# Hybrid attention and recurrent block with routed experts and final normalisation

A Trainium2 kernel in raw Bass, and a series of changes to it. Each change is traced through the code, then its result is given.

Five engine programs run side by side and are ordered by counting semaphores. `walk` takes 17 token tiles through the projection, attention, recurrent and routing stages, with the "A" stages one tile behind the "P" stages. The expert phase then loops over 32 experts and their blocks of 128 rows: the pool gathers rows from `h2_d` into `xg`, the PE transposes them through `b0` and `b1`, the vector engine copies them to `xT`, and the `w_g` and `w_u` products go through `b2` and `b7`. The scalar and vector engines form `aT`, the PE accumulates the `w_d` product in `b56`, the scalar engine copies that to `yrow`, and the pool scatters `yrow` to `rows_d` one block late. Here `xg` and `yrow` are the earlier buffers `xr` and `mix` under new names, and a last loop combines two rows per token and normalises.

## The inputs

The reference program's inputs, by name, type and shape:

~~~text
x_prompt: float32 [1, 2048, 1024]
x_sample: float32 [1, 64, 1024]
c_prompt: float32 [1, 1024]
c_sample: float32 [1, 1024]
cache_win_k: float32 [1, 1, 128, 2, 64]
cache_win_v: float32 [1, 1, 128, 2, 64]
state_conv: float32 [1, 1, 3, 1024]
state_C: float32 [1, 1, 4, 128, 128]
state_n: float32 [1, 1, 4, 128]
state_m: float32 [1, 1, 4]
w_ada: float32 [1, 1024, 6144]
b_ada: float32 [1, 6144]
g_norm_mix: float32 [1, 1024]
g_norm_ffn: float32 [1, 1024]
w_in: float32 [1, 1024, 2824]
attn_sinks: float32 [1, 8]
conv_w: float32 [1, 4, 1024]
conv_b: float32 [1, 1024]
b_igate: float32 [1, 4]
b_fgate: float32 [1, 4]
g_mhnorm: float32 [1, 512]
w_out: float32 [1, 1024, 1024]
w_router_group: float32 [1, 1024, 4]
b_router_group: float32 [1, 4]
w_router_expert: float32 [1, 1024, 32]
b_router_expert: float32 [1, 32]
w_exp_gate: float32 [1, 32, 1024, 512]
w_exp_up: float32 [1, 32, 1024, 512]
w_exp_down: float32 [1, 32, 512, 1024]
g_final: float32 [1024]
~~~

## The kernel

This version passes the check below. Parts that the changes do not touch are left out, as marked.

~~~python
from contextlib import ExitStack
import concourse.bass as bass
from concourse import mybir
F32 = mybir.dt.float32
I32 = mybir.dt.int32
U32 = mybir.dt.uint32
ALU = mybir.AluOpType
ACT = mybir.ActivationFunctionType
AX = mybir.AxisListType
P = 128
D = 1024
KT = D // P
SEQ, DEC, PAST = 2048, 64, 4096
NPT = SEQ // P
NT = NPT + 1
SAMPLE = NT - 1
CHUNK = 64
HD = 64
NH, NKV = 8, 2
G = NH // NKV
ROT = HD // 4
MH, MD = 4, 128
CW = 4
NG, EPG = 4, 8
NE = NG * EPG
FE = D // 2
FT = FE // P
CAP = NT
NB = NE * CAP
SLOTS = NB * P
TRASH = 2 * NT * P
EPS = 1e-6
BIG = 1e30
Q0, K0, C0, VM0, I0, F0, O0, DIN = 0, 512, 768, 1792, 2304, 2308, 2312, 2824
NADA = 6 * D // 512
STEPS = {"dve": 96, "act": 14, "pool": 6}
ORDER = ["A_qk", "P_q", "A_prep", "A_gate", "P_kv", "A_kr", "P_qk0", "A_s0", "P_qk1", "A_w", "A_p0",
# ... lines 38 to 40 left out
    def __init__(self, eng, s):
        self.eng, self.s, self.base, self.n = eng, s, 0, 0
    def __call__(self, ins):
        self.n += 1
        ins.then_inc(self.s, 1)
        self.eng.wait_ge(self.s, self.base + self.n)
def iteration(stages, t, par):
    for name in ORDER:
        f = stages.get(name)
        tile = t + {"P": 0, "A": -1, "N": 1}[name[0]]
        if f is None or isinstance(tile, int) and not 0 <= tile < NT:
            continue
        f(tile, par if name[0] == "P" else 1 - par)
def walk(eng, stages, steps=None, per_turn=0):
    if "N_norm" in stages:
        stages["N_norm"](0, 0)
    iteration(stages, 0, 0)
    iteration(stages, 1, 1)
    turns = NPT // 2 - 2
    start = steps.n if steps else 0
    with eng.Fori(0, turns) as i:
        if steps:
            steps.base, steps.n = i * per_turn, start
        iteration(stages, 2 * i + 2, 0)
        iteration(stages, 2 * i + 3, 1)
    if steps:
        if steps.n - start != per_turn:
            raise ValueError(f"{steps.s}: {steps.n - start} steps in a turn, not {per_turn}")
        steps.base, steps.n = 0, start + turns * per_turn
    iteration(stages, NPT - 2, 0)
    iteration(stages, NPT - 1, 1)
    iteration(stages, NPT, 0)
    iteration(stages, NT, 1)
def upto(v):
    return min(v, NT) if isinstance(v, int) else v
def build(nc, a, o):
    with ExitStack() as ctx:
        def sb(name, shape, dt=F32):
            return ctx.enter_context(nc.sbuf_tensor(name, shape, dt))
        def dram(name, shape):
            return nc.dram_tensor(name, shape, F32, kind="Internal").ap()
        S, spare = {}, {}
        def sem(name):
            if name not in S:
                S[name] = ctx.enter_context(nc.semaphore(name))
            return S[name]
        def wait(eng, name, val):
            if not isinstance(val, int) or val > 0:
                eng.wait_ge(sem(name), val)
        def apart(eng):
            if eng not in spare:
                spare[eng] = eng.alloc_register(f"spare{len(spare)}")
                eng.reg_mov(spare[eng], 0)
            eng.reg_add(spare[eng], spare[eng], 0)
# ... lines 95 to 104 left out
        WE = KT * FE
# ... lines 106 to 190 left out
        lists = smf[:, 0:5 * P].rearrange("p (a b) -> p a b", a=5)
        xg, xT, aT, eT, yrow = xr, hT, qT, wT, mix
        f_r = [[big[:, (4 * i + j) * D:(4 * i + j + 1) * D] for j in range(4)] for i in range(2)]
        f_g = [sb("f_g0", [P, 2]), sb("f_g1", [P, 2])]
        b0 = ctx.enter_context(nc.psum_tensor("b0", [P, 512], F32))
        b1 = ctx.enter_context(nc.psum_tensor("b1", [P, 512], F32))
        b2 = ctx.enter_context(nc.psum_tensor("b2", [P, 512], F32))
        b34 = ctx.enter_context(nc.psum_tensor("b34", [P, 1024], F32))
        b56 = ctx.enter_context(nc.psum_tensor("b56", [P, 1024], F32))
        b7 = ctx.enter_context(nc.psum_tensor("b7", [P, 512], F32))
        def row(ap):
            return ap.rearrange("(a n) -> a n", a=1)
        def rows(t):
            return slice(t * P, t * P + P) if isinstance(t, int) else bass.ds(t * P, P)
        def one(t):
            return slice(t, t + 1) if isinstance(t, int) else bass.ds(t, 1)
        def prev(t, p, own, sample):
            return sample if isinstance(t, int) and t in (0, SAMPLE) else own[1 - p]
        def head2(bank, h):
            at = (h // 2) * 512 + (h % 2) * (MD + 1)
            return bank[:, at:at + MD + 1]
        ctx.enter_context(nc.allow_non_contiguous_dma(reason="a few small columns"))
        block = ctx.enter_context(nc.Block())
        @block.sync
        def _(sp):
            def move(name, to, frm):
                sp.dma_start(to, frm).then_inc(sem(name), 16)
# ... lines 218 to 267 left out
            def modrow(to, s_, m, name="rows_in"):
                move(name, to[:], mods_d[s_:s_ + 1, m * D:(m + 1) * D].broadcast_to([P, D]))
# ... lines 270 to 272 left out
            def load_x(t, p):
                if isinstance(t, int) and t == 0:
                    return
                wait(sp, "g_n1", t)
                wait(sp, "g_pt1", t - 1)
                move("x_in", smf, a["x"][rows(t), :])
            def load_rope(t, p):
                wait(sp, "rope_ok", t)
                move("rope_in", rope_t[:], a["rope"][rows(t), :])
            def load_xr(t, p):
                wait(sp, "st_done", 32 * t)
                move("xr_in", xr[:], a["x"][rows(t), :])
# ... lines 285 to 296 left out
            def states(t, p):
                if isinstance(t, int) and t in (NPT - 1, SAMPLE):
                    s_ = "p" if t < NPT else "s"
                    wait(sp, "state_ok", 1 + (t == SAMPLE))
                    move("state_out", o[f"C_{s_}"].rearrange("h v k -> v h k"), kw[:])
                    move("state_out", o[f"n_{s_}"].rearrange("h k -> k h"), (C_p, C_s)[t == SAMPLE][:, :, MD])
                    move("state_out", o[f"m_{s_}"].rearrange("(n a) -> n a", a=1), m_st[p][:])
            def stores(t, p):
                wait(sp, "h2", t + 1)
                move("st_done", x1_d[rows(t), :], xr[:])
                move("st_done", h2_d[rows(t), :], mix[:])
                if isinstance(t, int) and t == NPT - 1:
                    modrow(row_gate, 1, 2)
                    modrow(row_s2, 1, 3)
                    modrow(row_g2, 1, 4)
            walk(sp, {"N_norm": load_x, "P_q": load_rope, "A_gate": load_xr, "A_kr": windows,
                      "A_s1": states, "A_route": stores})
            def weights(e, k):
                for j, name in enumerate(("w_g", "w_u", "w_d")):
                    src = a[name][e] if isinstance(e, int) else a[name][bass.ds(e, 1), :, :]
                    pat = "(p k) n -> p (k n)" if isinstance(e, int) else "a (p k) n -> p (a k n)"
                    move(f"we_in{k}", we[k][j], src.rearrange(pat, p=P))
# ... lines 319 to 334 left out
            with sp.Fori(0, NE // 2 - 1) as i:
                for k in range(2):
                    used = sp.value_load(cnt_i[0:1, 1, bass.ds(2 * i + k + 1, 1)], min_val=0, max_val=NB)
                    sp.wait_ge(sem("dn"), used)
                    weights(2 * i + k + 2, k)
            blocks = sp.value_load(cnt_i[0:1, 2, 0:1], min_val=0, max_val=NB)
            sp.wait_ge(sem("dn"), blocks)
            sp.wait_ge(sem("row_st"), 16 * blocks + 16)
            def out_tile(t, k, half):
                n = DEC if isinstance(t, int) and t == SAMPLE else P
# ... lines 345 to 352 left out
            def y_store(t, k, half):
                sp.wait_ge(sem("y_ok"), t + 1)
                if isinstance(t, int) and t == SAMPLE:
                    move(f"y_out{k}", o["y_s"], f_r[k][3][0:DEC, :])
                else:
                    move(f"y_out{k}", o["y_p"][rows(t), :], f_r[k][3][:])
# ... lines 359 to 369 left out
            wait(sp, "y_out0", 16 * (NPT // 2 + 1))
            wait(sp, "y_out1", 16 * (NPT // 2))
            wait(sp, "kv_out", 16 * 4)
            wait(sp, "win_out", 16 * 4)
            wait(sp, "state_out", 16 * 6)
            sp.wait_ge(sem("st_done"), 32 * NT)
        @block.gpsimd
        def _(pool):
            st = Steps(pool, sem("pool_step"))
            def rotate(t, p):
                wait(pool, "rope_in", 16 * (t + 1))
                wait(pool, "c_q", t + 1)
                wait(pool, "c_kv", t + 1)
                qk = qkv[:, 0:10, :]
                cos = rope_t[:, 0:ROT].rearrange("p (a c) -> p a c", a=1).broadcast_to([P, 10, ROT])
                msin = rope_t[:, ROT:ROT + 8].rearrange("p (a c) -> p a c", a=1).broadcast_to([P, 10, 8])
                sin = rope_t[:, ROT + 8:2 * ROT].rearrange("p (a c) -> p a c", a=1).broadcast_to([P, 10, 8])
                pool.tensor_tensor(rt[:, 0, :, :], qk[:, :, 0:ROT], cos, ALU.mult)
                pool.tensor_tensor(rt[:, 1, :, 0:8], qk[:, :, 8:16], msin, ALU.mult)
                st(pool.tensor_tensor(rt[:, 1, :, 8:16], qk[:, :, 0:8], sin, ALU.mult))
                pool.tensor_tensor(qk[:, :, 0:ROT], rt[:, 0, :, :], rt[:, 1, :, :], ALU.add).then_inc(sem("rope_ok"), 1)
                wait(pool, "g_pv1", t)
                apart(pool)
                pool.tensor_copy(vk[p][:], qkv[:, 10:12, :]).then_inc(sem("vk_ok"), 1)
            def scatter(t, p):
                wait(pool, "scat", 32 * t)
                apart(pool)
                wait(pool, "dst_ok", t + 1)
                st(pool.tensor_copy(tok_s[:, 0:1], tokid[:, one(t)]))
                apart(pool)
                st(pool.tensor_scalar(tok_s[:, 1:2], tok_s[:, 0:1], float(NT * P), 0.0, ALU.add, ALU.add))
                apart(pool)
                for k in range(2):
                    pool.indirect_dma_start(list_d, bass.IndirectOffsetOnAxis(ap=dst[:, k:k + 1], axis=0),
                                            tok_s[:, k:k + 1], None).then_inc(sem("scat"), 16)
            wait(pool, "list_init", 16 * 5)
            wait(pool, "const_in", 16 * 21)
            walk(pool, {"A_qk": rotate, "A_route": scatter}, st, STEPS["pool"])
            st(pool.tensor_copy(sidx[:], sidx_f[:]))
            wait(pool, "yrow_ok", 1)
            wait(pool, "idx_ok", 1)
            wait(pool, "cnt_ok", 1)
            wait(pool, "st_done", 32 * NT)
            with pool.Fori(0, NE) as e:
                n = pool.value_load(cnt_i[0:1, 0, bass.ds(e, 1)], min_val=1, max_val=CAP)
                g0 = pool.value_load(cnt_i[0:1, 1, bass.ds(e, 1)], min_val=0, max_val=NB)
                with pool.Fori(0, n) as b:
                    wait(pool, "gath", 16 * (g0 + b))
                    apart(pool)
                    pool.wait_ge(sem("g_x1"), g0 + b)
                    pool.tensor_copy(idx[:], idx_all[:, bass.ds(e * CAP + b, 1)]).then_inc(sem("idx1"), 1)
                    wait(pool, "idx1", g0 + b + 1)
                    apart(pool)
                    pool.indirect_dma_start(xg[:], None, h2_d, bass.IndirectOffsetOnAxis(ap=idx[:], axis=0)).then_inc(sem("gath"), 16)
                    wait(pool, "ye", g0 + b)
                    apart(pool)
                    pool.indirect_dma_start(rows_d, bass.IndirectOffsetOnAxis(ap=sidx[:], axis=0), yrow[:], None).then_inc(sem("row_st"), 16)
                    wait(pool, "row_st", 16 * (g0 + b + 1))
                    apart(pool)
                    pool.tensor_copy(sidx[:], sidx_all[:, bass.ds(e * CAP + b, 1)]).then_inc(sem("sidx1"), 1)
                    pool.wait_ge(sem("sidx1"), g0 + b + 1)
            blocks = pool.value_load(cnt_i[0:1, 2, 0:1], min_val=0, max_val=NB)
            wait(pool, "ye", blocks)
            apart(pool)
            pool.indirect_dma_start(rows_d, bass.IndirectOffsetOnAxis(ap=sidx[:], axis=0), yrow[:], None).then_inc(sem("row_st"), 16)
        @block.scalar
        def _(act):
            st = Steps(act, sem("act_step"))
            A = nc.scalar.activation
            copy = ACT.Copy
            act.preload_act_table_set("natural_log_exp_and_others")
            wait(act, "c_in", 16)
            A(cs[:], cc[:], ACT.Exp, scale=-1.0).then_inc(sem("c_exp"), 1)
            def norm(t, p):
                wait(act, "x_in", 16 * (t + 1))
                wait(act, "g_inter", upto(t - 1))
                wait(act, "c_num", t - 1)
                st(A(yf, smf, ACT.Square, accum_out=nr[:, 0:1]))
                st(A(nr[:, 1:2], nr[:, 0:1], ACT.Ln, bias=eps_c[:, 0:1], scale=1.0 / D))
                st(A(nr[:, 2:3], nr[:, 1:2], ACT.Exp, scale=-0.5))
                A(smf, smf, copy, scale=nr[:, 2:3]).then_inc(sem("xn_ok"), 1)
            def evac_q(t, p):
                wait(act, "g_q", t + 1)
                wait(act, "g_tk", t)
                wait(act, "vk_ok", t)
                if isinstance(t, int) and t == SAMPLE:
                    wait(act, "kv_out", 32)
                A(qkv[:, 0:8, :].rearrange("p a b -> p (a b)"), b2[:], copy).then_inc(sem("c_q"), 1)
            def evac_kv(t, p):
                wait(act, "g_kv", t + 1)
                A(qkv[:, 8:12, :].rearrange("p a b -> p (a b)"), b0[:, 0:256], copy).then_inc(sem("c_kv"), 1)
            def evac_c(i, bank):
                def f(t, p):
                    wait(act, f"g_qk{i}", t + 1)
                    wait(act, "conv_ok", t)
                    A(cT[:, 4 * i:4 * i + 4, CW - 1:], bank[:].rearrange("p (a b) -> p a b", a=4), copy)\
                        .then_inc(sem(f"c_qk{i}"), 1)
                return f
            def evac_vm(t, p):
                wait(act, "g_vm", t + 1)
                wait(act, "g_delta", t)
                A(vmo[:, :, 0:MD], b1[:].rearrange("p (a b) -> p a b", a=MH), copy).then_inc(sem("c_vm"), 1)
            def evac_o(t, p):
                wait(act, "g_o", t + 1)
                wait(act, "mixed_h", t)
                A(og[:].rearrange("p a b -> p (a b)"), b2[:], ACT.Exp, scale=-1.0).then_inc(sem("c_o"), 1)
            def prep(t, p):
                wait(act, "conv_y", t + 1)
                wait(act, "g_n1", upto(t + 2))
                A(smf, yf, ACT.Exp, scale=-1.0).then_inc(sem("silu_e"), 1)
# ... lines 480 to 497 left out
            def probs(j):
                def f(t, p):
                    wait(act, f"smax{j}", t + 1)
                    for g in range(G):
                        A(sm[:, g, :], sm[:, g, :], ACT.Exp, bias=at4[:, 1, g:g + 1], scale=HD ** -0.5,
                          accum_out=at4[:, 2, g:g + 1])
                    A(at4[:, 3, :], at4[:, 3, :], ACT.Exp).then_inc(sem(f"probs{j}"), 1)
                return f
            def w_exp(t, p):
                wait(act, "w_arg", t + 1)
                for h in range(MH):
                    last = A(wT[:, h, :], wT[:, h, :], ACT.Exp, bias=cols[:, h:h + 1])
                last.then_inc(sem("w_exp"), 1)
            def turn(j):
                def f(t, p):
                    wait(act, f"g_pt{j}", t + 1)
                    A(pT[:, 1, :, :], b34[:, 512:1024].rearrange("p (a b) -> p a b", a=4), copy).then_inc(sem(f"c_pta{j}"), 1)
                return f
            def inter(t, p):
                wait(act, "g_inter", t + 1)
                wait(act, "g_negm", t + 1)
                for h in range(MH):
                    last = A(num[:, h, :], head2(b34, h), copy, scale=cols[:, 64 + h:65 + h])
                last.then_inc(sem("c_inter"), 1)
# ... lines 522 to 530 left out
            def mixT(t, p):
                wait(act, "g_mx0", t + 1)
                A(mT[:, 0:4, :], b2[:].rearrange("p (a b) -> p a b", a=4), copy).then_inc(sem("c_mx0"), 1)
                wait(act, "g_mx1", t + 1)
                A(mT[:, 4:8, :], b0[:].rearrange("p (a b) -> p a b", a=4), copy).then_inc(sem("c_mx1"), 1)
            def proj(t, p):
                wait(act, "x1_ok", t + 1)
                st(A(yf, xr[:], ACT.Square, accum_out=nr[:, 4:5]))
                st(A(nr[:, 5:6], nr[:, 4:5], ACT.Ln, bias=eps_c[:, 0:1], scale=1.0 / D))
                A(nr[:, 6:7], nr[:, 5:6], ACT.Exp, scale=-0.5).then_inc(sem("rstd2"), 1)
            def route(t, p):
                for i, bank in ((0, b0), (1, b1)):
                    wait(act, f"g_hT{i}", t + 1)
                    A(mT[:, 4 * i:4 * i + 4, :], bank[:].rearrange("p (a b) -> p a b", a=4), copy).then_inc(sem(f"c_hT{i}"), 1)
                wait(act, "g_max", t + 1)
                A(rc[:, 4:8], lg8[:, 0:NG], ACT.Exp, bias=rc[:, 0:1], accum_out=rc[:, 1:2]).then_inc(sem("g_exp"), 1)
                wait(act, "e_dif", t + 1)
                A(rc[:, 10:11], rc[:, 9:10], ACT.Exp).then_inc(sem("e_exp"), 1)
            wait(act, "const_in", 16 * 21)
            wait(act, "init_ok", 1)
            walk(act, {"N_norm": norm, "P_q": evac_q, "P_kv": evac_kv, "P_qk0": evac_c(0, b1), "P_qk1": evac_c(1, b2),
                       "P_vm": evac_vm, "P_o": evac_o, "A_prep": prep, "A_gate": gate, "A_kr": kr,
                       "A_s0": probs(0), "A_s1": probs(1), "A_w": w_exp, "A_p0": turn(0), "A_p1": turn(1),
# ... lines 554 to 556 left out
            with act.Fori(0, NE) as e:
                n = act.value_load(cnt_i[0:1, 0, bass.ds(e, 1)], min_val=1, max_val=CAP)
                g0 = act.value_load(cnt_i[0:1, 1, bass.ds(e, 1)], min_val=0, max_val=NB)
                with act.Fori(0, n) as b:
                    for j in range(FT):
                        act.wait_ge(sem("gu"), FT * (g0 + b) + j + 1)
                        A(eT[:, j, :], (b2, b7)[j % 2][:, 0:P], ACT.Exp, scale=-1.0)\
                            .then_inc(sem("ge"), 1)
                    act.wait_ge(sem("dn"), g0 + b + 1)
                    act.wait_ge(sem("row_st"), 16 * (g0 + b + 1))
                    A(yrow[:], b56[:], copy).then_inc(sem("ye"), 1)
            def last_norm(t, k, n=P):
                act.wait_ge(sem("f_x"), t + 1)
                st(A(f_r[k][3][0:n, :], f_r[k][2][0:n, :], ACT.Square, accum_out=nr[0:n, 0:1]))
                st(A(nr[0:n, 1:2], nr[0:n, 0:1], ACT.Ln, bias=eps_c[0:n, 0:1], scale=1.0 / D))
                A(nr[0:n, 2:3], nr[0:n, 1:2], ACT.Exp, scale=-0.5).then_inc(sem("f_rs"), 1)
# ... lines 573 to 580 left out
        def _(pe):
            mm = nc.tensor.matmul
            def tr(out, in_, n=P):
                return nc.tensor.transpose(out, in_, ident[0:n, 0:n])
# ... lines 585 to 595 left out
            def norm(t, p):
# ... lines 597 to 605 left out
                last.then_inc(sem("g_n1"), 1)
            def rowgroup(name, bank, c0, n, free, extra=0):
                def f(t, p):
                    wait(pe, "c_n1", t + 1)
                    wait(pe, free, t - 1 if extra else t + 1)
                    for k in range(KT):
                        last = mm(bank[:, 0:n], hT[:, k, :], w_in[:, k, c0:c0 + n], start=k == 0, stop=k == KT - 1)
                    last.then_inc(sem(name), 1)
                return f
            def colgroup(i, bank, free, extra):
                def f(t, p):
                    wait(pe, "c_n1", t + 1)
                    wait(pe, free, t - 1 if extra else t + 1)
                    for c in range(4):
                        for k in range(KT):
                            at = C0 + (4 * i + c) * P
                            last = mm(bank[:, c * P:(c + 1) * P], w_in[:, k, at:at + P], hT[:, k, :],
                                      start=k == 0, stop=k == KT - 1)
                    last.then_inc(sem(f"g_qk{i}"), 1)
                return f
            def gates(t, p):
                wait(pe, "c_kv", t + 1)
                for i, at in ((0, I0), (1, F0)):
                    for k in range(KT):
                        last = mm(b0[0:MH, i * P:(i + 1) * P], w_in[:, k, at:at + MH], hT[:, k, :], start=k == 0, stop=k == KT - 1)
                last.then_inc(sem("g_gates"), 1)
            def qk(t, p):
# ... lines 633 to 640 left out
            def gate(t, p):
                wait(pe, "diag_ok", t + 1)
                wait(pe, "att1", t)
                mm(b7[:], negones[:], md, start=True, stop=True).then_inc(sem("g_negm"), 1)
                wait(pe, "stk_ok", t + 1)
                tr(b34[:, 640:768], stk[:])
                mm(b34[:, 768:768 + MH], ones[0:MH, :], dd[:], start=True, stop=True).then_inc(sem("g_cols"), 1)
# ... lines 648 to 671 left out
            def intra(t, p):
                wait(pe, "c_T", t + 1)
                wait(pe, "c_kw", t + 1)
                for h in range(MH):
                    last = mm(head2(b56, h), wT[:, h, :], vmo[:, h, :], start=True, stop=True)
                last.then_inc(sem("g_intra"), 1)
            def pv(j):
                def f(t, p):
# ... lines 680 to 688 left out
                    for g in range(G):
                        at = j * 256 + g * HD
                        mm(b7[:, at:at + HD], pT[:, 0, g, :], vp[:, j, :], start=True, stop=False)
                        last = mm(b7[:, at:at + HD], pT[:, 1, g, :], vk[p][:, j, :], start=False, stop=True)
                    last.then_inc(sem(f"g_pv{j}"), 1)
                return f
            def inter(t, p):
                C = C_s if isinstance(t, int) and t == SAMPLE else C_p
# ... lines 697 to 708 left out
            def mixT(t, p):
# ... lines 710 to 712 left out
                for k in range(4):
                    last = tr(b2[:, k * P:(k + 1) * P], mix[:, k:D:KT])
                last.then_inc(sem("g_mx0"), 1)
                wait(pe, "c_n0", upto(t + 3))
                wait(pe, "c_gates", upto(t + 2))
                for k in range(4):
                    last = tr(b0[:, k * P:(k + 1) * P], mix[:, 4 + k:D:KT])
                last.then_inc(sem("g_mx1"), 1)
            def proj(t, p):
                wait(pe, "c_mx1", t + 1)
                wait(pe, "c_n1", upto(t + 3))
                wait(pe, "c_vm", upto(t + 2))
                for i, bank in ((0, b1), (1, b2)):
                    for k in range(KT):
                        last = mm(bank[:], mT[:, k, :], w_out[:, k, i * 512:(i + 1) * 512], start=k == 0, stop=k == KT - 1)
                    last.then_inc(sem(f"g_pr{i}"), 1)
            def route(t, p):
                wait(pe, "h2", t + 1)
                for i, bank in ((0, b0), (1, b1)):
                    for k in range(4):
                        last = tr(bank[:, k * P:(k + 1) * P], mix[:, 4 * i + k:D:KT])
                    last.then_inc(sem(f"g_hT{i}"), 1)
                wait(pe, "c_hT1", t + 1)
                for k in range(KT):
                    last = mm(b2[:, 0:NG + NE], mT[:, k, :], w_r[:, k, :], start=k == 0, stop=k == KT - 1)
                last.then_inc(sem("g_lg"), 1)
                wait(pe, "M_ok", t + 1)
                mm(b2[:, 64:64 + NE], lower[:], oh[:, 2, :], start=True, stop=False)
                mm(b2[:, 64:64 + NE], ones[:], Msum[:], start=False, stop=True).then_inc(sem("g_rank"), 1)
            wait(pe, "win_in", 16 * KT)
            wait(pe, "wout_in", 16)
            walk(pe, {"N_norm": norm, "P_q": rowgroup("g_q", b2, Q0, 512, "c_rank", 1),
                      "P_kv": rowgroup("g_kv", b0, K0, 256, "c_hT0", 1),
                      "P_qk0": colgroup(0, b1, "c_hT1", 1), "P_qk1": colgroup(1, b2, "c_q", 0),
                      "P_gates": gates, "P_vm": rowgroup("g_vm", b1, VM0, 512, "c_qk0"),
                      "P_o": rowgroup("g_o", b2, O0, 512, "c_qk1"), "A_qk": qk, "A_gate": gate, "A_kr": kr,
                      "A_s0": scores(0), "A_s1": scores(1), "A_w": intra, "A_p0": pv(0), "A_p1": pv(1),
                      "A_inter": inter, "A_mixT": mixT, "A_proj": proj, "A_route": route})
            wait(pe, "Msum_ok", NT)
            wait(pe, "c_rank", NT)
            mm(b2[:, 0:NE], ones[:], Msum[:], start=True, stop=True).then_inc(sem("g_cnt"), 1)
            wait(pe, "lists_in", 16 * 5)
            for j in range(5):
                n = min(P, NB - j * P)
                last = tr(b34[:, j * P:j * P + n], lists[0:n, j, :], n)
            last.then_inc(sem("g_lists"), 1)
            wait(pe, "cnt_ok", 1)
            wait(pe, "idx_ok", 1)
            def expert(e, k, i):
                w_g, w_u, w_d = we[k]
                w_g = w_g.rearrange("p (k m j) -> p k m j", k=KT, j=FT)
                w_u = w_u.rearrange("p (k m j) -> p k m j", k=KT, j=FT)
                w_d = w_d.rearrange("p (j n) -> p j n", j=FT)
                n = pe.value_load(cnt_i[0:1, 0, bass.ds(e, 1)], min_val=1, max_val=CAP)
                g0 = pe.value_load(cnt_i[0:1, 1, bass.ds(e, 1)], min_val=0, max_val=NB)
                wait(pe, f"we_in{k}", 48 * (i + 1))
                apart(pe)
                with pe.Fori(0, n) as b:
                    g = g0 + b
                    pe.wait_ge(sem("gath"), 16 * (g + 1))
                    for q, bank in ((0, b0), (1, b1)):
                        for c in range(4):
                            last = tr(bank[:, c * P:(c + 1) * P], xg[:, 4 * q + c:D:KT])
                        last.then_inc(sem(f"g_x{q}"), 1)
                    pe.wait_ge(sem("c_x"), g + 1)
                    for j in range(FT):
                        if j >= 2:
                            pe.wait_ge(sem("a_ok"), FT * g + j - 1)
                        for q, wt in ((0, w_g), (1, w_u)):
                            bank, at = (b2, b7)[j % 2], q * P
                            for c in range(KT):
                                last = mm(bank[:, at:at + P], wt[:, c, :, j], xT[:, c, :], start=c == 0, stop=c == KT - 1)
                        last.then_inc(sem("gu"), 1)
                    pe.wait_ge(sem("ye"), g)
                    for j in range(FT):
                        pe.wait_ge(sem("a_ok"), FT * g + j + 1)
                        for q in range(2):
                            last = mm(b56[:, q * 512:(q + 1) * 512], aT[:, j, :], w_d[:, j, q * 512:(q + 1) * 512],
                                      start=j == 0, stop=j == FT - 1)
                    last.then_inc(sem("dn"), 1)
            with pe.Fori(0, NE // 2) as i:
                expert(2 * i, 0, i)
                expert(2 * i + 1, 1, i)
        @block.vector
        def _(dve):
            st = Steps(dve, sem("dve_step"))
            v = nc.vector
            def bc(ap, shape):
                return ap.rearrange("p (a c) -> p a c", c=1).broadcast_to(shape)
            v.memset(cT[:], 0.0)
            v.memset(stk[:], 0.0)
            v.memset(Msum[:], 0.0)
            v.memset(C_p[:], 0.0)
            v.memset(m_st[1][:], 0.0)
            v.memset(lg8[:], -3e38)
            v.memset(vmo[:, :, MD:MD + 1], 1.0)
            v.memset(ones[:], 1.0)
            v.memset(negones[:], -1.0)
            v.memset(one_c[:], 1.0)
            v.memset(eps_c[:], EPS).then_inc(sem("init_ok"), 1)
            wait(dve, "c_exp", 1)
            st(v.tensor_scalar(cs[:], cs[:], 1.0, None, ALU.add))
            st(v.reciprocal(cs[:], cs[:]))
            v.tensor_tensor(cs[:], cc[:], cs[:], ALU.mult).then_inc(sem("c_silu"), 1)
            wait(dve, "small_in", 16 * (4 + NADA))
            gm, gf = (z[:, :, :].rearrange("p a b -> p (a b)") for z in (mT, hT))
            for i in range(NADA):
                buf = (yf, smf, xr, mix, row_gate, row_g2)[i // 2]
                r = buf[0:2, (i % 2) * 512:(i % 2) * 512 + 512]
                wait(dve, "ada_mm", i + 1)
                out = v.tensor_tensor(r, (b0, b1)[i % 2][0:2, :], r, ALU.add)
                if i // 2 in (1, 4):
                    st(out)
# ... lines 826 to 832 left out
            def norm(t, p):
                s_ = 1 if isinstance(t, int) and t == SAMPLE else 0
                wait(dve, "modc_in", 16 * 4)
                wait(dve, "g_o", t)
                for i, bank in ((0, b0), (1, b1)):
                    wait(dve, f"g_n{i}", t + 1)
                    for c in range(4):
                        k = 4 * i + c
                        last = v.tensor_scalar(hT[:, k, :], bank[:, c * P:(c + 1) * P], mixc[:, s_, 0, k:k + 1],
                                               mixc[:, s_, 1, k:k + 1], ALU.mult, ALU.add)
                    last.then_inc(sem(f"c_n{i}"), 1)
            def gates_evac(t, p):
                wait(dve, "g_gates", t + 1)
                v.tensor_scalar(gr[:, 0, :], b0[0:MH, 0:P], b_i[:, 0:1], None, ALU.add)
                v.tensor_scalar(gr[:, 1, :], b0[0:MH, P:2 * P], b_f[:, 0:1], None, ALU.add).then_inc(sem("c_gates"), 1)
            def qk(t, p):
                wait(dve, "g_tk", t + 1)
                v.tensor_copy(qT[:], b34[:, 0:512].rearrange("p (a b) -> p a b", a=G))
                v.tensor_copy(kT[p][:], b34[:, 512:640]).then_inc(sem("c_tk"), 1)
            def prep(t, p):
# ... lines 853 to 868 left out
                if isinstance(t, int) and t >= NPT - 1:
                    at = P if t < NPT else DEC
                    st(v.tensor_copy(hist[t == SAMPLE][:].rearrange("p j c -> p c j"), cT[:, :, at:at + CW - 1]))
                new = hist_in[:].rearrange("p j c -> p c j") if isinstance(t, int) and t == NPT - 1 else cT[:, :, P:P + CW - 1]
                v.tensor_copy(cT[:, :, 0:CW - 1], new).then_inc(sem("conv_ok"), 1)
# ... lines 874 to 921 left out
            def weights(t, p):
                wait(dve, "g_negm", t + 1)
                v.tensor_tensor(wT[:], b7[:].rearrange("p (a b) -> p a b", a=MH),
                                cmask[:].rearrange("p (a b) -> p a b", a=1).broadcast_to([P, MH, P]), ALU.add).then_inc(sem("w_arg"), 1)
                wait(dve, "w_exp", t + 1)
                wait(dve, "g_sc", t + 1)
                v.tensor_tensor(wT[:], b56[:, 512:1024].rearrange("p (a b) -> p a b", a=MH), wT[:], ALU.mult).then_inc(sem("c_T"), 1)
            def attend(j):
                def f(t, p):
# ... lines 931 to 939 left out
                    v.tensor_tensor(mix[:, 256 * j:256 * j + 256].rearrange("p (a b) -> p a b", a=G),
                                    b7[:, 256 * j:256 * j + 256].rearrange("p (a b) -> p a b", a=G),
                                    bc(at4[:, 4, :], [P, G, HD]), ALU.mult).then_inc(sem(f"att{j}"), 1)
                return f
            def inter(t, p):
                C = C_s if isinstance(t, int) and t == SAMPLE else C_p
# ... lines 946 to 979 left out
            def proj(t, p):
# ... lines 981 to 983 left out
                wait(dve, "g_mx1", t + 1)
                for i, bank in ((0, b1), (1, b2)):
                    h = slice(512 * i, 512 * i + 512)
                    wait(dve, f"g_pr{i}", t + 1)
                    v.tensor_tensor(mix[:, h], bank[:], row_gate[:, h], ALU.mult).then_inc(sem(f"c_pr{i}"), 1)
                    wait(dve, f"c_pr{i}", t + 1)
                    last = v.tensor_tensor(xr[:, h], xr[:, h], mix[:, h], ALU.add)
# ... lines 991 to 994 left out
            def route(t, p):
                sample = isinstance(t, int) and t == SAMPLE
                io4, io32, slot0 = iotas[:, 0:NG], iotas[:, NG:NG + NE], iotas[:, NG + NE:]
                wait(dve, "g_lg", t + 1)
                v.tensor_tensor(lg8[:, 0:NG], b2[:, 0:NG], b_r[:, 0:NG], ALU.add)
                st(v.tensor_tensor(le[:], b2[:, NG:NG + NE], b_r[:, NG:NG + NE], ALU.add))
                apart(dve)
                st(v.max(gm8[:], lg8[:]))
# ... lines 1003 to 1023 left out
                wait(dve, "e_exp", t + 1)
                st(v.tensor_scalar(rc[:, 11:12], rc[:, 10:11], 1.0, None, ALU.add))
                st(v.tensor_tensor(rc[:, 11:12], rc[:, 11:12], rc[:, 1:2], ALU.mult))
                st(v.reciprocal(rc[:, 12:13], rc[:, 11:12]))
                v.tensor_copy(gate_all[:, 0, one(t)], rc[:, 12:13])
                v.tensor_tensor(gate_all[:, 1, one(t)], rc[:, 12:13], rc[:, 10:11], ALU.mult)
                wait(dve, "g_rank", t + 1)
                v.tensor_tensor(Msum[:], Msum[:], oh[:, 2, :], ALU.add).then_inc(sem("Msum_ok"), 1)
                v.tensor_tensor(oh[:, 3, :], b2[:, 64:64 + NE], slot0, ALU.add).then_inc(sem("c_rank"), 1)
                wait(dve, "c_rank", t + 1)
                for k in range(2):
                    st(v.tensor_tensor(oh[:, 4, :], oh[:, 3, :], oh[:, k, :], ALU.mult))
                    st(v.tensor_reduce(rc[:, 13 + k:14 + k], oh[:, 4, :], AX.X, ALU.add))
                if sample:
                    st(v.scalar_tensor_tensor(out=rc[:, 13:15], in0=rc[:, 13:15], scalar=padcol[:, 0:1], in1=padcol[:, 1:3],
                                              op0=ALU.mult, op1=ALU.add))
                wait(dve, "scat", 32 * t)
                v.tensor_copy(dst[:], rc[:, 13:15]).then_inc(sem("dst_ok"), 1)
            walk(dve, {"N_norm": norm, "P_gates": gates_evac, "A_qk": qk, "A_prep": prep, "A_gate": gate,
                       "A_s0": softmax(0), "A_s1": softmax(1), "A_w": weights, "A_p0": attend(0), "A_p1": attend(1),
                       "A_inter": inter, "A_mid": mid, "A_proj": proj, "A_route": route}, st, STEPS["dve"])
            wait(dve, "g_cnt", 1)
            st(v.tensor_scalar(cnt_f[:, 0, :], b2[0:1, 0:NE], P - 1.0, None, ALU.add))
            st(v.tensor_copy(cnt_i[:, 0, :], cnt_f[:, 0, :]))
            st(v.tensor_scalar(cnt_i[:, 0, :], cnt_i[:, 0, :], 7, None, ALU.arith_shift_right))
            st(v.tensor_copy(cnt_f[:, 0, :], cnt_i[:, 0, :]))
            st(v.tensor_scalar(cnt_f[:, 0, :], cnt_f[:, 0, :], 1.0, None, ALU.max))
            st(v.tensor_tensor_scan(cnt_f[:, 1, :], ones[0:1, 0:NE], cnt_f[:, 0, :], 0.0, ALU.mult, ALU.add))
            st(v.tensor_tensor(cnt_f[:, 2, :], cnt_f[:, 1, :], cnt_f[:, 0, :], ALU.subtract))
            v.tensor_copy(cnt_i[:, 0, :], cnt_f[:, 0, :])
            v.tensor_copy(cnt_i[:, 2, :], cnt_f[:, 1, NE - 1:NE].broadcast_to([1, NE]))
            v.tensor_copy(cnt_i[:, 1, :], cnt_f[:, 2, :]).then_inc(sem("cnt_ok"), 1)
            wait(dve, "g_lists", 1)
            st(v.tensor_copy(sidx_all, b34[:, 0:NB]))
            st(v.tensor_scalar(smf[:, 0:NB], b34[:, 0:NB], float(NT * P), -float(NT * P), ALU.is_ge, ALU.mult))
            st(v.tensor_tensor(smf[:, 0:NB], b34[:, 0:NB], smf[:, 0:NB], ALU.add))
            st(v.tensor_scalar(num_f, smf[:, 0:NB], float(NT * P), -float(NT * P), ALU.is_ge, ALU.mult))
            wait(dve, "rstd2", NT)
            v.tensor_tensor(idx_all, smf[:, 0:NB], num_f, ALU.add).then_inc(sem("idx_ok"), 1)
            v.memset(yrow[:], 0.0).then_inc(sem("yrow_ok"), 1)
            wait(dve, "cnt_ok", 1)
            base = st.n
            with dve.Fori(0, NE) as e:
                n = dve.value_load(cnt_i[0:1, 0, bass.ds(e, 1)], min_val=1, max_val=CAP)
                g0 = dve.value_load(cnt_i[0:1, 1, bass.ds(e, 1)], min_val=0, max_val=NB)
                with dve.Fori(0, n) as b:
                    g = g0 + b
                    for i, bank in ((0, b0), (1, b1)):
                        dve.wait_ge(sem(f"g_x{i}"), g + 1)
                        last = v.tensor_copy(xT[:, 4 * i:4 * i + 4, :], bank[:].rearrange("p (a b) -> p a b", a=4))
                    last.then_inc(sem("c_x"), 1)
                    for j in range(FT):
                        bank = (b2, b7)[j % 2]
                        q = FT * g + j
                        dve.wait_ge(sem("ge"), q + 1)
                        v.tensor_scalar(eT[:, j, :], eT[:, j, :], 1.0, None, ALU.add).then_inc(sem("s_one"), 1)
                        dve.wait_ge(sem("s_one"), q + 1)
                        v.reciprocal(eT[:, j, :], eT[:, j, :]).then_inc(sem("s_rec"), 1)
                        dve.wait_ge(sem("s_rec"), q + 1)
                        v.tensor_tensor(eT[:, j, :], bank[:, 0:P], eT[:, j, :], ALU.mult).then_inc(sem("s_silu"), 1)
                        dve.wait_ge(sem("s_silu"), q + 1)
                        v.tensor_tensor(aT[:, j, :], bank[:, P:2 * P], eT[:, j, :], ALU.mult).then_inc(sem("a_ok"), 1)
            wait(dve, "rows4_in", 48)
            def last_rows(t, k, half, n=P):
                r0, r1, x1, out = (z[0:n, :] for z in f_r[k])
                gate5 = row_s2 if isinstance(t, int) and t == SAMPLE else row_gate
                dve.wait_ge(sem(f"x1_in{k}"), 48 * (half + 1))
                g_ = f_g[k]
                st(v.tensor_copy(g_[:], gate_all[:, :, one(t)].rearrange("p a b -> p (a b)")))
                st(v.tensor_scalar(r0, r0, g_[0:n, 0:1], None, ALU.mult))
                st(v.scalar_tensor_tensor(out=r0, in0=r1, scalar=g_[0:n, 1:2], in1=r0, op0=ALU.mult, op1=ALU.add))
                st(v.tensor_tensor(r0, r0, gate5[0:n, :], ALU.mult))
                v.tensor_tensor(x1, x1, r0, ALU.add).then_inc(sem("f_x"), 1)
                dve.wait_ge(sem("f_rs"), t + 1)
                v.scalar_tensor_tensor(out=out, in0=x1, scalar=nr[0:n, 2:3], in1=row_g2[0:n, :], op0=ALU.mult, op1=ALU.mult)\
                    .then_inc(sem("y_ok"), 1)
            start = st.n
            with dve.Fori(0, NPT // 2) as i:
                st.base, st.n = 8 * i, start
                last_rows(2 * i, 0, i)
                last_rows(2 * i + 1, 1, i)
            st.base, st.n = 0, start + 8 * (NPT // 2)
            last_rows(SAMPLE, 0, NPT // 2, DEC)
_INS = ["x", "c_both", "w_ada", "b_ada", "g_mix", "g_ffn", "w_in", "sinks", "taps", "b_ig", "b_fg", "g_mh", "w_out",
        "w_r", "b_r", "w_g", "w_u", "w_d", "g_final", "cache_k", "cache_v", "state_conv", "state_C", "state_n",
        "state_m", "c_ident", "c_cmask", "c_lower", "c_amask", "c_iotas", "c_tokid", "c_padcol", "c_trash", "rope"]
def kernel(**inp):
    import numpy as np
# ... lines 1112 to 1141 left out
    a["c_iotas"] = np.tile(np.concatenate([np.arange(NG), np.arange(NE), np.arange(NE) * CAP * P]), (P, 1)).astype(f)
    a["c_tokid"] = (i[:, None] + P * np.arange(NT)[None, :]).astype(f)
    a["c_trash"] = np.tile(TRASH + i, (P, 1)).astype(f)
# ... lines 1145 to 1153 left out
    for name in _INS:
        arrays[f"in_{name}"] = np.ascontiguousarray(a[name])
        ins[name] = nc.dram_tensor(f"in_{name}", arrays[f"in_{name}"].shape, F32, kind="ExternalInput").ap()
# ... lines 1157 to 1160 left out
    for name, shape in shapes.items():
        outs[name] = nc.dram_tensor(f"out_{name}", shape, F32, kind="ExternalOutput").ap()
# ... lines 1163 to 1172 left out
~~~

## The check

Each version is built for the chip and then run in the instruction-level simulator with its race detector on. The run must end, and the outputs must be finite and agree with the reference within bounds. A version can fail by a data race (a PSUM bank conflict among them), a semaphore race, a deadlock, NaN or inf, wrong values, a read of memory that it has not written, or a refusal by the build. The simulator fills memory that was never written with NaN and refuses most reads of bytes that still belong to an earlier tile.

## Change 1, to the kernel above

~~~diff
--- before.py
+++ after.py
@@ -406,7 +406,6 @@
             wait(pool, "const_in", 16 * 21)
             walk(pool, {"A_qk": rotate, "A_route": scatter}, st, STEPS["pool"])
             st(pool.tensor_copy(sidx[:], sidx_f[:]))
-            wait(pool, "yrow_ok", 1)
             wait(pool, "idx_ok", 1)
             wait(pool, "cnt_ok", 1)
             wait(pool, "st_done", 32 * NT)
@@ -414,14 +413,13 @@
                 n = pool.value_load(cnt_i[0:1, 0, bass.ds(e, 1)], min_val=1, max_val=CAP)
                 g0 = pool.value_load(cnt_i[0:1, 1, bass.ds(e, 1)], min_val=0, max_val=NB)
                 with pool.Fori(0, n) as b:
-                    wait(pool, "gath", 16 * (g0 + b))
+                    pool.wait_ge(sem("g_x1"), g0 + b + 1)
                     apart(pool)
-                    pool.wait_ge(sem("g_x1"), g0 + b)
                     pool.tensor_copy(idx[:], idx_all[:, bass.ds(e * CAP + b, 1)]).then_inc(sem("idx1"), 1)
                     wait(pool, "idx1", g0 + b + 1)
                     apart(pool)
                     pool.indirect_dma_start(xg[:], None, h2_d, bass.IndirectOffsetOnAxis(ap=idx[:], axis=0)).then_inc(sem("gath"), 16)
-                    wait(pool, "ye", g0 + b)
+                    wait(pool, "ye", g0 + b + 1)
                     apart(pool)
                     pool.indirect_dma_start(rows_d, bass.IndirectOffsetOnAxis(ap=sidx[:], axis=0), yrow[:], None).then_inc(sem("row_st"), 16)
                     wait(pool, "row_st", 16 * (g0 + b + 1))
@@ -429,7 +427,7 @@
                     pool.tensor_copy(sidx[:], sidx_all[:, bass.ds(e * CAP + b, 1)]).then_inc(sem("sidx1"), 1)
                     pool.wait_ge(sem("sidx1"), g0 + b + 1)
             blocks = pool.value_load(cnt_i[0:1, 2, 0:1], min_val=0, max_val=NB)
-            wait(pool, "ye", blocks)
+            wait(pool, "ye", blocks + 1)
             apart(pool)
             pool.indirect_dma_start(rows_d, bass.IndirectOffsetOnAxis(ap=sidx[:], axis=0), yrow[:], None).then_inc(sem("row_st"), 16)
         @block.scalar
@@ -755,6 +753,8 @@
             for j in range(5):
                 n = min(P, NB - j * P)
                 last = tr(b34[:, j * P:j * P + n], lists[0:n, j, :], n)
+                if j == 0:
+                    last.then_inc(sem("g_x1"), 1)
             last.then_inc(sem("g_lists"), 1)
             wait(pe, "cnt_ok", 1)
             wait(pe, "idx_ok", 1)
@@ -783,7 +783,7 @@
                             for c in range(KT):
                                 last = mm(bank[:, at:at + P], wt[:, c, :, j], xT[:, c, :], start=c == 0, stop=c == KT - 1)
                         last.then_inc(sem("gu"), 1)
-                    pe.wait_ge(sem("ye"), g)
+                    pe.wait_ge(sem("ye"), g + 1)
                     for j in range(FT):
                         pe.wait_ge(sem("a_ok"), FT * g + j + 1)
                         for q in range(2):
@@ -1060,7 +1060,7 @@
             st(v.tensor_scalar(num_f, smf[:, 0:NB], float(NT * P), -float(NT * P), ALU.is_ge, ALU.mult))
             wait(dve, "rstd2", NT)
             v.tensor_tensor(idx_all, smf[:, 0:NB], num_f, ALU.add).then_inc(sem("idx_ok"), 1)
-            v.memset(yrow[:], 0.0).then_inc(sem("yrow_ok"), 1)
+            v.memset(yrow[:], 0.0).then_inc(sem("ye"), 1)
             wait(dve, "cnt_ok", 1)
             base = st.n
             with dve.Fori(0, NE) as e:
@@ -1069,7 +1069,7 @@
                 with dve.Fori(0, n) as b:
                     g = g0 + b
                     for i, bank in ((0, b0), (1, b1)):
-                        dve.wait_ge(sem(f"g_x{i}"), g + 1)
+                        dve.wait_ge(sem(f"g_x{i}"), g + 1 + i)
                         last = v.tensor_copy(xT[:, 4 * i:4 * i + 4, :], bank[:].rearrange("p (a b) -> p a b", a=4))
                     last.then_inc(sem("c_x"), 1)
                     for j in range(FT):
~~~

The zeroing of `yrow` now increments `ye` instead of `yrow_ok`, the first list transpose increments `g_x1`, several waits move up by one, and the pool's `gath` wait goes. Two things are to be checked: whether every wait on `ye` and `g_x1` stands for the same event as before, and whether `idx` is rewritten only after the previous gather has finished with it.

`ye` gets one increment from the memset of `yrow` and one from each scalar copy into `yrow`. Block 0's copy waits for `row_st` at 16, hence for the first scatter, and that scatter waits for `ye` at 1. So the first increment is the memset's, which stands before the vector engine's expert loop. A value of `g + 1` then means the memset and `g` copies, and the pool's two waits and the PE's wait all moved by that one. `g_x1` is incremented by the PE alone, list transpose first. `g + 1 + i` asks `g_x0` for `g + 1` and `g_x1` for `g + 2`; the pool's `g0 + b + 1` asks for the list and `g` blocks.

`idx` is rewritten behind that pool wait. For block `g` it covers the transposes of block `g - 1`, which the PE starts only with `gath` at `16 * g`. One gather is in flight at a time, and the Trainium skill's page "DMA: Bandwidth & Descriptors" says that the full 16 means all data has landed. The previous gather has finished with `idx`.

Verdict: it passes the check.

Result: the version passed the check.

## Change 2, to the kernel above

~~~diff
--- before.py
+++ after.py
@@ -406,7 +406,6 @@
             wait(pool, "const_in", 16 * 21)
             walk(pool, {"A_qk": rotate, "A_route": scatter}, st, STEPS["pool"])
             st(pool.tensor_copy(sidx[:], sidx_f[:]))
-            wait(pool, "yrow_ok", 1)
             wait(pool, "idx_ok", 1)
             wait(pool, "cnt_ok", 1)
             wait(pool, "st_done", 32 * NT)
~~~

The pool no longer waits on `yrow_ok`, which the vector engine's memset of `yrow` increments, before its expert loop. Two things are to be checked: whether the waits that remain place the pool's first scatter from `yrow` after that memset, and whether the scalar engine's first copy of `b56` into `yrow` is ordered after the memset as well.

The vector engine writes `idx_all` with an increment of `idx_ok`, and its next instruction is `v.memset(yrow[:], 0.0)`, which increments `yrow_ok`. The pool still waits for `idx_ok`, `cnt_ok` and `st_done`. The first two come from vector instructions ahead of the memset, and `st_done` counts the sync engine's stores. In block 0 the loop's waits on `gath`, `g_x1` and `ye` all ask for 0, and `idx1` is the pool's own. So the first scatter from `yrow` is issued with the vector engine known only up to the write of `idx_all`, one instruction short of the memset.

The scalar engine's first copy waits for `dn` at 1. Those matmuls wait on `a_ok`, which comes from vector instructions queued behind the memset in a strict FIFO, with the two `xT` copies and more between. That copy follows the memset.

The first scatter does not. Whatever rows `sidx_f` names, it reads `yrow` while the memset may still be writing it, which is a data race on `yrow`.

Verdict: it fails with a data race.

Result: the version failed with a data race.

~~~text
RaceCondition: Single-core race (core 0)
READ(mix) without proper synchronization with prior op WRITE(mix) which is DVE instruction #2317, but this READ is only synchronized with DVE instructions through #2316. The current op is SDMA packets on SWDGE queue 0 (qPoolDynamic) engines 0,1,2,3,4,5,6,7,8,9,10,11,12,13,14,15 (#35 on engine 0).
Prior Instruction I-6147 : DVE Memset out=[dt.float32@mix_set:[[1024, 128], [1, 1024]]] mode=Const constant=0  update:S[yrow_ok]++1
Current Instruction I-790 :  PL DMACopy out=[dt.float32@rows_d_set:[[1024, 4480], [1, 1024]]] in=[dt.float32@mix_set:[[1024, 128], [1, 1024]], dt.int32@sidx_set:[[1, 128], [1, 1]], R[Pool_last_index_788]] queue=qPoolDynamic mode=Copy oob_is_err=True cce_op=AluOpType.bypass single_packet=False ant_dge_precooked=False  update:S[row_st]+=16
~~~

## Change 3, to the kernel above

~~~diff
--- before.py
+++ after.py
@@ -779,7 +779,8 @@
                         if j >= 2:
                             pe.wait_ge(sem("a_ok"), FT * g + j - 1)
                         for q, wt in ((0, w_g), (1, w_u)):
-                            bank, at = (b2, b7)[j % 2], q * P
+                            bank = b2 if q == 0 else b7
+                            at = (j % 2) * 256
                             for c in range(KT):
                                 last = mm(bank[:, at:at + P], wt[:, c, :, j], xT[:, c, :], start=c == 0, stop=c == KT - 1)
                         last.then_inc(sem("gu"), 1)
~~~

The expert matmuls now put every `w_g` product in `b2` and every `w_u` product in `b7`, at column 0 or 256 by the parity of `j`. Two things are to be checked: whether the scalar and vector engines read each product at the bank and columns where the PE writes it, and whether the `a_ok` wait keeps the PE out of a bank while another engine reads it.

The scalar engine reads `(b2, b7)[j % 2][:, 0:P]`, and the vector engine reads columns `0:P` and `P:2 * P` of that same bank. The PE now writes the `w_u` product of `j` = 0 to `b7` at column 0, while the vector engine looks for it in `b2` at columns 128 to 255. For `j` = 1 the scalar engine reads `b7` at column 0, which holds that `w_u` product. Values and places no longer match.

Before these matmuls the PE waits on `a_ok` only `if j >= 2`. After the `w_u` matmuls of `j` = 0 it increments `gu` and goes straight on to the `w_g` matmuls of `j` = 1, now in `b2` at column 256. In block 0 the scalar engine's first `ACT.Exp` waits for `gu` at 1 and reads `b2` at columns 0 to 127. The columns differ, but the Trainium skill's page "PSUM — Partial Sum Buffer" says that two engines on one bank and quadrant collide whatever their bytes.

This conflict comes at the first `ACT.Exp`; the misplaced products would show later, in the outputs. The race on `b2` ends it.

Verdict: it fails with a data race.

Result: the version failed with a data race.

~~~text
PsumBankConflict: PSUM bank conflict (core 0): Activation READ(b2) and the earlier PE WRITE(b2) both use PSUM bank 2, partitions 0-31, and nothing orders them: the earlier instruction is PE instruction #4193 and engine Activation is only synchronized with PE instructions through #4185. Two engines may not access one 2048-byte PSUM bank within the same 32-partition quadrant at the same time, reads included and whether or not their bytes overlap (here partitions 0-127 on PE and 0-127 on Activation): the bank is one single-ported RAM per partition and the hardware does not arbitrate. On trn2 the NEFF runs to completion and NRT reports TRAINIUM_NC_ERROR_TYPE_PSUM_COLLISION (NRT_EXEC_COMPLETED_WITH_ERR, code 1004), a colliding read can return corrupted data and a colliding Activation or DVE write is mostly dropped; measured for every pairing of a PE write, an Activation read or write and a DVE read or write in one block, clean across quadrants and across banks. Order the two with a semaphore wait, or put them on different banks. (neuron-cc's scheduler fences such pairs, in a pass concourse does not run; Tile serializes the accesses to each PSUM bank.)
[cut]
~~~

## Change 4, on top of change 1

~~~diff
--- before.py
+++ after.py
@@ -427,7 +427,7 @@
                     pool.tensor_copy(sidx[:], sidx_all[:, bass.ds(e * CAP + b, 1)]).then_inc(sem("sidx1"), 1)
                     pool.wait_ge(sem("sidx1"), g0 + b + 1)
             blocks = pool.value_load(cnt_i[0:1, 2, 0:1], min_val=0, max_val=NB)
-            wait(pool, "ye", blocks + 1)
+            wait(pool, "ye", blocks)
             apart(pool)
             pool.indirect_dma_start(rows_d, bass.IndirectOffsetOnAxis(ap=sidx[:], axis=0), yrow[:], None).then_inc(sem("row_st"), 16)
         @block.scalar
~~~

After its expert loop, the pool waits for `ye` to reach `blocks` instead of `blocks + 1` before the final scatter from `yrow`. Two things are to be checked: whether the waits before that scatter place it after the scalar engine's last copy of `b56` into `yrow`, and whether the sync engine's wait for `row_st` at `16 * blocks + 16` still means that `rows_d` holds every block's result.

In the version it starts from, `ye` counts the memset of `yrow` once and each scalar copy once, so the last block's copy brings it to `blocks + 1`. In its last loop trip the pool already waited for `ye` at `g0 + b + 1`, which is `blocks` there. The new wait for `blocks` holds without a pause and covers the memset and `blocks - 1` copies. The last copy waits for `dn` and for `row_st` at `16 * blocks`, a count that the last scatter inside the loop supplies. The pool leaves its loop after that same count. From there the final scatter reads `yrow` while the last copy writes `yrow`, and neither waits for the other.

The final scatter still adds its 16, so `row_st` reaches `16 * blocks + 16` and the sync engine goes on. `dn` at `blocks` says only that the matmuls into `b56` are finished. The last block's rows in `rows_d` can hold the previous block's values. The overlap on `yrow` is a data race.

Verdict: it fails with a data race.

Result: the version failed with a data race.

~~~text
RaceCondition: Single-core race (core 0)
WRITE(mix) without proper synchronization with prior op READ(mix) that updates row_st to 800, but this WRITE only waited on row_st >= 784. The prior op is SDMA packets on SWDGE queue 0 (qPoolDynamic) engines 0,1,2,3,4,5,6,7,8,9,10,11,12,13,14,15 (#132 on engine 0).
Prior Instruction I-813 :  PL DMACopy out=[dt.float32@rows_d_set:[[1024, 4480], [1, 1024]]] in=[dt.float32@mix_set:[[1024, 128], [1, 1024]], dt.int32@sidx_set:[[1, 128], [1, 1]], R[Pool_last_index_811]] queue=qPoolDynamic mode=Copy oob_is_err=True cce_op=AluOpType.bypass single_packet=False ant_dge_precooked=False  update:S[row_st]+=16
[cut]
~~~

## Change 5, on top of change 1

~~~diff
--- before.py
+++ after.py
@@ -783,7 +783,7 @@
                             for c in range(KT):
                                 last = mm(bank[:, at:at + P], wt[:, c, :, j], xT[:, c, :], start=c == 0, stop=c == KT - 1)
                         last.then_inc(sem("gu"), 1)
-                    pe.wait_ge(sem("ye"), g + 1)
+                    pe.wait_ge(sem("ye"), g)
                     for j in range(FT):
                         pe.wait_ge(sem("a_ok"), FT * g + j + 1)
                         for q in range(2):
~~~

Before a block's `w_d` matmuls into `b56`, the PE now waits for `ye` to reach `g` instead of `g + 1`. Two things are to be checked: whether `ye` at `g`, with the memset of `yrow` counted, stands for the scalar engine's copy of the previous block out of `b56`, and whether the `a_ok` waits, through `ge`, place the first of these matmuls after that copy.

In the version it starts from, the first `ye` increment is the memset of `yrow` and each scalar copy out of `b56` adds one. For block `g` of at least 1, `ye` at `g` therefore means the memset and `g - 1` copies, none later than that of block `g - 2`. The copy of block `g - 1` is not covered by this wait. In block 0 the wait asks for 0, and `b56` holds no expert result yet.

The first `w_d` matmul also waits for `a_ok` at `FT * g + 1`. The vector engine adds `FT` per block, in order, so that count is its product for `j` = 0 of block `g`, made after waiting for `ge` at `FT * g + 1`. The `ACT.Exp` behind that count stands after `A(yrow[:], b56[:], copy)` of block `g - 1` in the scalar program. The Trainium skill's page "PSUM — Partial Sum Buffer" states that this engine's queue is strict FIFO, and four vector operations follow, the last of which moves `a_ok`. The copy has left `b56` before the PE writes it.

Verdict: it passes the check.

Result: the version passed the check.
